# A change to a kernel

A Trainium2 kernel in raw Bass. Each change is traced through the code before it is run; then its result is given, and at the end why.

## The inputs

From the reference program:

~~~python
D_MODEL = 1024
BATCH = 1
SEQ = 1024
DEPTH = 1
DEC_BATCH = 8
DEC_SEQ = 1
PAST_LEN = 8192
PAGE_SIZE = 128
D_MLSTM = D_MODEL // 2
N_HEADS = 4
DK = D_MLSTM // N_HEADS
DV = DK
CHUNK = 128
D_CONV = D_MODEL - D_MLSTM
CONV_W = 31
D_IN = 4 * D_MLSTM + 2 * N_HEADS + 2 * D_CONV
N_GROUPS = 4
EXP_PER_GROUP = 8
N_EXPERTS = N_GROUPS * EXP_PER_GROUP
TOP_K = 2
D_EXPERT = 256
EPS = 1e-6
kernel_name = "hymba_mlstm_conformer_hiermoe_step"
_drawn_inputs = setup_inputs
def setup_inputs(seed: int = 0) -> dict:
    key = jax.random.key(seed)
    ks = jax.random.split(key, 32)
    f32 = jnp.float32
    def nrm(k, shape, scale):
        return jax.random.normal(k, shape, f32) * scale
    return {
        "x_prompt": nrm(ks[0], (BATCH, SEQ, D_MODEL), 1.0),
        "x_sample": nrm(ks[1], (DEC_BATCH, DEC_SEQ, D_MODEL), 1.0),
        "c_prompt": nrm(ks[2], (BATCH, D_MODEL), 1.0),
        "c_sample": nrm(ks[3], (DEC_BATCH, D_MODEL), 1.0),
        "state_mlstm_C": nrm(ks[4], (DEPTH, DEC_BATCH, N_HEADS, DK, DV), 0.1),
        "state_mlstm_n": nrm(ks[5], (DEPTH, DEC_BATCH, N_HEADS, DK), 0.1),
        "state_mlstm_m": nrm(ks[6], (DEPTH, DEC_BATCH, N_HEADS), 1.0),
        "cache_conv": nrm(ks[7], (DEPTH, DEC_BATCH, CONV_W - 1, D_CONV), 0.5),
        "w_ada": nrm(ks[8], (DEPTH, D_MODEL, 6 * D_MODEL), 0.5 * D_MODEL ** -0.5),
        "b_ada": nrm(ks[9], (DEPTH, 6 * D_MODEL), 0.02),
        "norm1_g": 1.0 + nrm(ks[10], (DEPTH, D_MODEL), 0.05),
        "w_in": nrm(ks[11], (DEPTH, D_MODEL, D_IN), D_MODEL ** -0.5),
        "b_igate": nrm(ks[12], (DEPTH, N_HEADS), 0.1),
        "b_fgate": 3.0 + nrm(ks[13], (DEPTH, N_HEADS), 0.5),
        "mh_norm_g": 1.0 + nrm(ks[14], (DEPTH, N_HEADS, DV), 0.05),
        "w_dw": nrm(ks[15], (DEPTH, CONV_W, 1, D_CONV), CONV_W ** -0.5),
        "b_dw": nrm(ks[16], (DEPTH, D_CONV), 0.02),
        "conv_ln_g": 1.0 + nrm(ks[17], (DEPTH, D_CONV), 0.05),
        "conv_ln_b": nrm(ks[18], (DEPTH, D_CONV), 0.02),
        "w_out": nrm(ks[19], (DEPTH, D_MODEL, D_MODEL), D_MODEL ** -0.5),
        "norm2_g": 1.0 + nrm(ks[20], (DEPTH, D_MODEL), 0.05),
        "w_grp_router": nrm(ks[21], (DEPTH, D_MODEL, N_GROUPS), D_MODEL ** -0.5),
        "b_grp_router": nrm(ks[22], (DEPTH, N_GROUPS), 0.01),
        "w_exp_router": nrm(ks[23], (DEPTH, D_MODEL, N_EXPERTS), D_MODEL ** -0.5),
        "b_exp_router": nrm(ks[24], (DEPTH, N_EXPERTS), 0.01),
        "w_gate": nrm(ks[25], (DEPTH, N_EXPERTS, D_MODEL, D_EXPERT), D_MODEL ** -0.5),
        "w_up": nrm(ks[26], (DEPTH, N_EXPERTS, D_MODEL, D_EXPERT), D_MODEL ** -0.5),
        "w_down": nrm(ks[27], (DEPTH, N_EXPERTS, D_EXPERT, D_MODEL), D_EXPERT ** -0.5),
        "final_g": 1.0 + nrm(ks[28], (D_MODEL,), 0.05),
    }
def setup_inputs(seed=0):
    import zlib
    import numpy as np
    out = dict(_drawn_inputs(seed))
    spreads = {}
    factors = {'mh_norm_g': 5.838,
     'b_dw': 6.632,
     'conv_ln_g': 6.049,
     'conv_ln_b': 8.0,
     'norm2_g': 3.067,
     'b_grp_router': 8.0,
     'b_exp_router': 8.0}
    for name, (base, spread) in spreads.items():
        noise = np.random.default_rng([zlib.crc32(name.encode()), seed]).standard_normal(out[name].shape)
        drawn = base * np.exp(spread * noise) if base else spread * noise
        out[name] = __import__('jax').numpy.asarray(drawn.astype(out[name].dtype))
    for name, factor in factors.items():
        out[name] = (out[name] * factor).astype(out[name].dtype)
    return out
~~~

## The kernel

This version passes the check below. Parts that the changes do not touch are left out, as marked.

~~~python
from contextlib import ExitStack
import concourse.bass as bass
from concourse import mybir
F32 = mybir.dt.float32
F32R = mybir.dt.float32r
BF16 = mybir.dt.bfloat16
I32 = mybir.dt.int32
ALU = mybir.AluOpType
ACT = mybir.ActivationFunctionType
AXX = mybir.AxisListType.X
P = 128
D = 1024
KD = D // P
T = 1024
NC_ = T // P
S = 8
# ... lines 17 to 22 stand in the diff
CW = 31
PAD = CW - 1
ZW = PAD + T + S
SC = PAD + T
# ... lines 27 to 29 left out
ACC = (6, 7, 6)
TURNED = (7, 6, 7)
U0, GB0, Q0, K0, V0, O0 = 0, 4, 8, 12, 16, 20
# ... lines 33 to 48 left out
NV = 80
VM, VB, VLG, VLB = 64, 68, 72, 76
AG = 2048
NAG = 6 * D // AG
MB = 6 * D // P
# ... lines 54 to 71 left out
        self.eng, self.sem, self.n = eng, sem, 0
# ... lines 73 to 77 left out
    def last(self, ins):
        self.n += 1
        ins.then_inc(self.sem, 1)
        return ins
    def wait(self):
        self.eng.wait_ge(self.sem, self.n)
def build(nc, x_prompt, x_sample, c_prompt, c_sample, C0, n0, m0, cache, w_ada, b_ada, norm1_g, w_in,
# ... lines 85 to 95 left out
    with ExitStack() as ctx:
        sems = {}
        def sem(name):
            if name not in sems:
                sems[name] = ctx.enter_context(nc.semaphore(name))
            return sems[name]
        def step(name):
            return sem("steps_" + STEP[name][0])
        def after(name):
            return STEP[name][1]
# ... lines 106 to 108 left out
        def mark():
            marks_used[0] += 1
            return marks[0:1, marks_used[0] - 1:marks_used[0]]
        def sb(scope, name, shape, dt=F32):
            return scope.enter_context(nc.sbuf_tensor(name, shape, dt))
        def both(scope, raw, lo, shape):
            place = ExitStack()
            first = sb(place, raw, shape)
            place.close()
            return first, sb(scope, lo, shape, F32R)
        ctx.enter_context(nc.allow_non_contiguous_dma(reason="vectors of 32 and 512 elements, turned"))
        ps = ctx.enter_context(nc.psum_tensor("ps", [P, 8, 512], F32))
        marks = sb(ctx, "marks", [1, 64])
        ident = sb(ctx, "ident", [P, P])
        ones = sb(ctx, "ones", [P, P])
        spread = sb(ctx, "spread", [P, 4, 32])
        ustrict = sb(ctx, "ustrict", [P, P])
        identb = sb(ctx, "identb", [P, P], BF16)
        causal = sb(ctx, "causal", [P, P], BF16)
        epst = sb(ctx, "epst", [P, 1])
        vT = sb(ctx, "vT", [P, NV])
        wdT = sb(ctx, "wdT", [P, CB, CW])
        modT = sb(ctx, "modT", [P, MB, 9])
        A1 = sb(ctx, "A1", [P, KD, 9])
        A2 = modT[:, 4 * KD:5 * KD, :]
# ... lines 134 to 139 stand in the diff
        iot = sb(ctx, "iot", [P, P])
        val = sb(ctx, "val", [P, NT, 2])
        tokid = sb(ctx, "tokid", [P, NT, 2], I32)
        none = sb(ctx, "none", [P, NOV + 2], I32)
        lists = sb(ctx, "lists", [P, MT], I32)
        glists = sb(ctx, "glists", [P, MT], I32)
        gcur = sb(ctx, "gcur", [P, 2, 1], I32)
        scur = sb(ctx, "scur", [P, 2, 1], I32)
        passed = sb(ctx, "passed", [1, 2])
        ovx = sb(ctx, "ovx", [1, NOV + 2], I32)
        nov = sb(ctx, "nov", [1, 1], I32)
# ... lines 151 to 167 left out
        wada = sb(stA, "wada", [P, 8, AG])
        c9T = sb(stA, "c9T", [P, KD, 9])
        modr = sb(stA, "modr", [P, 512])
# ... lines 171 to 174 left out
        gi = sb(stG, "gi", [H, NTOK])
        gf = sb(stG, "gf", [H, NTOK])
        gt = sb(stG, "gt", [H, NTOK])
        mrow = sb(stG, "mrow", [H, NTOK])
        brow = sb(stG, "brow", [H, NTOK])
        mprev = sb(stG, "mprev", [H, NC_])
        ghi = sb(stG, "ghi", [P, KD, 32 + H], F32R)
        glo = sb(stG, "glo", [P, KD, 32 + H], F32R)
        stG.close()
        z = sb(st1, "z", [P, NZ, ZW])
        place = ExitStack()
# ... lines 186 to 193 stand in the diff
        crow = sb(stB, "crow", [4 * PAD, 2, CB * P])
        stB.close()
        wout = sb(st1, "wout", [P, KD, D])
        wr = sb(st1, "wr", [P, KD, NR])
        rbias = sb(st1, "rbias", [P, NR])
        bcv = sb(st1, "bcv", [P, 3, D])
# ... lines 200 to 301 left out
        def gate_rows(dve, chain):
# ... lines 303 to 328 left out
            dve.memset(mark(), 0.0).then_inc(step("rows_in"), 1)
        def act_rest(act, chain):
            def signal(name):
                chain.wait()
                act.activation(mark(), epst[0:1, 0:1], ACT.Copy).then_inc(step(name) if name in STEP else sem(name), 1)
            def conv_rstd_s():
                act.wait_ge(step("csq_ps"), after("csq_ps"))
                chain(act.activation(crstd[:, T:NTOK], ps[:, 5, 0:S], ACT.Ln, bias=epst[:, :], scale=1.0 / (CB * P)))
                act.activation(mark(), epst[0:1, 0:1], ACT.Copy).then_inc(step("csq_read"), 1)
            def conv_rstd():
                act.wait_ge(step("sumsq_ps"), after("sumsq_ps"))
                chain(act.activation(crstd[:, 0:T], ps[:, MEAN:MEAN + 2, :].rearrange("p b n -> p (b n)"), ACT.Ln,
                                     bias=epst[:, :], scale=1.0 / (CB * P)))
                act.activation(crstd[:, :], crstd[:, :], ACT.Exp, scale=-0.5).then_inc(step("crstd_ready"), 1)
            def conv_swish(first, end):
                for b in range(first, end):
                    act.wait_ge(sem("conv_scaled"), b + 1)
                    chain.last(act.activation(z[:, GB0 + b, PAD:ZW], z[:, GB0 + b, PAD:ZW], ACT.Silu,
                                              scale=vT[:, VLG + b:VLG + b + 1], bias=vT[:, VLB + b:VLB + b + 1]))
# ... lines 348 to 356 left out
            def tile_stats(i, n):
# ... lines 358 to 363 left out
                act.activation(ssq[0:n, b, 1:2], ssq[0:n, b, 1:2], ACT.Exp, scale=-0.5).then_inc(sem("rstd_ready"), 1)
# ... lines 365 to 379 left out
            def sample_rstd():
                act.wait_ge(step("fold_sum_ps"), after("fold_sum_ps"))
                chain(act.activation(fsq[:, 1:2], ps[:, 4, 0:1], ACT.Ln, bias=epst[:, :], scale=1.0 / D))
                act.activation(fsq[:, 1:2], fsq[:, 1:2], ACT.Exp, scale=-0.5).then_inc(step("fold_rstd"), 1)
# ... lines 384 to 400 left out
            def from_state(c):
# ... lines 402 to 404 left out
                for h in range(H):
                    act.activation(n2s[:, h, :], ps[:, h // 2, (h % 2) * VA:(h % 2) * VA + VA], ACT.Copy,
                                   scale=rowsT[:, c, h:h + 1]).then_inc(sem("n2_ready"), 1)
            def head_rstd(c):
                act.wait_ge(sem("var_ready"), c + 1)
                chain(act.activation(lst[:, 2, :], bag[:, :, 1], ACT.Ln, bias=epst[:, :]))
                act.activation(lst[:, 3, :], lst[:, 2, :], ACT.Exp, scale=-0.5).then_inc(sem("hrstd_ready"), 1)
# ... lines 412 to 419 left out
            act.activation(vtok[:, :], ps[0:S, 1, :], ACT.Copy).then_inc(step("vtok_ready"), 1)
# ... lines 421 to 428 left out
            for c in range(1, NC_):
# ... lines 430 to 436 left out
                if c == 2:
                    act.wait_ge(step("svar_ps"), after("svar_ps"))
                    act.activation(ntok[:, :], ps[0:S * H, 5, 128:128 + DH], ACT.Copy).then_inc(step("nnew_ready"), 1)
                    chain(act.activation(sm[:, 8, :], ps[:, 5, 0:S * H], ACT.Ln, bias=epst[:, :], scale=1.0 / DH))
                    act.activation(sm[:, 8, :], sm[:, 8, :], ACT.Exp, scale=-0.5).then_inc(step("srstd_ready"), 1)
# ... lines 442 to 454 left out
            act.activation(vtok[0:H, 0:DH], ps[0:H, 0, 0:DH], ACT.Copy).then_inc(step("final_n_ready"), 1)
# ... lines 456 to 459 left out
        def rows_turned(dve, chain):
# ... lines 461 to 467 left out
            dve.memset(mark(), 0.0).then_inc(step("sB_ready"), 1)
# ... lines 469 to 473 left out
        def sample_conv(dve, chain):
# ... lines 475 to 481 left out
            dve.memset(mark(), 0.0).then_inc(step("cT_copied"), 1)
# ... lines 483 to 488 left out
            dve.memset(mark(), 0.0).then_inc(step("conv_sum"), 1)
        def out_gate(dve, chain, h):
            dve.wait_ge(sem("z_evac"), 2 + O0 + h + 1)
            chain.last(dve.tensor_scalar(z[:, O0 + h, PAD:ZW], z[:, O0 + h, PAD:ZW], vT[:, VM + h:VM + h + 1], None, ALU.mult))
        def dve_rest(dve, chain):
            def signal(name):
                chain.wait()
                dve.memset(mark(), 0.0).then_inc(step(name) if name in STEP else sem(name), 1)
# ... lines 497 to 502 left out
            for k in range(2):
                half = slice(512 * k, 512 * (k + 1))
                dve.wait_ge(sem("squares"), k + 2)
                chain(dve.tensor_tensor(z[:, U0:U0 + 2, half], z[:, U0:U0 + 2, half], z[:, U0 + 2:U0 + 4, half], ALU.add))
                dve.tensor_tensor(z[:, U0, half], z[:, U0, half], z[:, U0 + 1, half], ALU.add).then_inc(sem("squares_summed"), 1)
            dve.wait_ge(sem("z_done"), NZ + 2)
            chain(dve.memset(h2[:, 0:3 * P], 0.0))
            dve.tensor_copy(h2[:, 0:H * S * S].rearrange("p (h x) -> p h x", h=H)[:, :, 0:S * S:S + 1],
                            z[:, Q0:Q0 + H, SC:ZW]).then_inc(step("query_ready"), 1)
# ... lines 512 to 515 left out
            dve.tensor_copy(sorted_rows.rearrange("p k (i s) -> p i k s", i=3),
                            modT[:, 2 * KD:5 * KD, 1:9].rearrange("p (i k) s -> p i k s", i=3)).then_inc(step("fold_sorted"), 1)
# ... lines 518 to 603 left out
            def slot_read(k):
# ... lines 605 to 624 left out
                dve.memset(mark(), 0.0).then_inc(sem("slot_read"), 1)
# ... lines 626 to 759 left out
            dve.memset(mark(), 0.0).then_inc(step("mlstm_done"), 1)
# ... lines 761 to 786 left out
        def conv_tails(pe):
# ... lines 788 to 792 left out
            channel_sums(pe, ps[:, 6, 0:S], lambda b: z[:, GB0 + b, SC:ZW]).then_inc(step("cmean_ps"), 1)
# ... lines 794 to 799 left out
        def pe_rest(pe):
# ... lines 801 to 839 left out
            def inputs(c):
# ... lines 841 to 854 left out
                if c == 0:
                    pe.wait_ge(sem("z_evac"), NZ + 2)
# ... lines 857 to 949 left out
            def slot(k):
# ... lines 951 to 955 left out
                    mm = rank(k - 1, rows[SEQ[k - 1]])
                if k == NT:
                    mm = counts()
# ... lines 959 to 964 stand in the diff
                pe.wait_ge(sem("num_ready"), 1)
                for b in range(S):
                    for h in range(H):
                        mm = pe.matmul(ps[32 * h:32 * h + S, 5, QR], query(h, b), c0(b, h),
                                       start=(b == 0), stop=(b == S - 1), skip_group_check=True)
# ... lines 970 to 972 left out
            pe.wait_ge(sem("z_evac"), NZ + 2)
# ... lines 974 to 985 left out
            pe.transpose(ps[:, 0, 0:S * H], ntok[:, :], ident[0:S * H, 0:S * H]).then_inc(step("n0T_ps"), 1)
# ... lines 987 to 993 left out
            for c in range(1, NC_):
# ... lines 995 to 1010 left out
                if c == 2:
                    pe.wait_ge(sem("num_ready"), 2)
                    pe.wait_ge(step("ssq_ready"), after("ssq_ready"))
                    pe.transpose(ps[0:S * H, 5, 128:128 + DH], sm[:, 11, :], ident[:, :]).then_inc(step("nnew_ps"), 1)
                    pe.matmul(ps[:, 5, 0:32], ones[:, :], sm[:, 7, :], start=True, stop=True).then_inc(step("svar_ps"), 1)
# ... lines 1016 to 1022 left out
                if c == 1:
                    pe.wait_ge(step("sh_ready"), after("sh_ready"))
                    pe.matmul(ps[:, 5, 0:32], ones[:, :], sm[:, 6, :], start=True, stop=True).then_inc(step("smean_ps"), 1)
# ... lines 1026 to 1045 left out
            out_conv(NC_ - 1)
            pe.transpose(ps[0:H, 0, 0:DH], caug[:, :, DH], ident[:, :]).then_inc(step("final_n_ps"), 1)
            heads_turned(NC_ - 1)
            slot(NT - 3)
# ... lines 1050 to 1059 stand in the diff
        def gate_up_load(sp, e, s, free):
            if free is not None:
                sp.wait_ge(sem("gu_ps"), free)
            for i, w in enumerate((w_gate, w_up)):
# ... lines 1064 to 1070 left out
        def moe_loads(sp):
# ... lines 1072 to 1079 left out
            sp.dma_start(fgb[:, :], final_g.rearrange("(o n) -> o n", o=1).broadcast_to([P, D])).then_inc(sem("fg_in"), 16)
# ... lines 1081 to 1131 left out
        def moe_pool(pool, chain):
            pool.wait_ge(step("mlstm_done"), after("mlstm_done"))
            pool.memset(xg[:, :, :], 0.0).then_inc(step("xg_zero"), 1)
            def gather(b, at):
                pool.indirect_dma_start(out=xg[:, b, :], out_offset=None, in_=h2_dram,
                                        in_offset=bass.IndirectOffsetOnAxis(ap=at, axis=0),
                                        bounds_check=NTOK - 1, oob_is_err=False).then_inc(sem(f"xg_in{b}"), 16)
# ... lines 1139 to 1142 left out
            def scatter(b, at):
                pool.indirect_dma_start(out=ye_dram, in_=ysb[:, b, :], in_offset=None,
                                        out_offset=bass.IndirectOffsetOnAxis(ap=at, axis=0),
                                        bounds_check=2 * NTOK - 1, oob_is_err=False).then_inc(sem(f"ye_out{b}"), 16)
# ... lines 1147 to 1161 left out
            def late_scatter(e, b, passes, free):
# ... lines 1163 to 1166 left out
                pool.tensor_tensor(passed[0:1, 1:2], ones[0:1, 0:1], ones[0:1, 0:1], ALU.add).then_inc(sem("scur_ready"), 1)
# ... lines 1168 to 1170 left out
            with pool.Fori(QUADS, QUADS + MORE) as r:
                with pool.If(nq + QUADS > r):
                    for q in range(NS):
# ... lines 1174 to 1177 left out
                        pool.tensor_tensor(passed[0:1, 0:1], ones[0:1, 0:1], ones[0:1, 0:1], ALU.add)                            .then_inc(sem("gcur_ready"), 1)
# ... lines 1179 to 1188 left out
        def moe_act(act, chain):
            def e_hi(e, s, turn, free):
                if free is not None:
                    act.wait_ge(sem("gu_ps"), free)
                for i in range(2):
                    act.wait_ge(sem(f"{'gu'[i]}_in{s}"), turn)
                    act.activation(ehi[:, s % 2, i, :, :], eraw[:, s, i, :, :], ACT.Copy).then_inc(sem("ehi_ready"), 1)
            def d_hi(e, s, turn, free):
# ... lines 1197 to 1199 left out
                act.activation(dhi[:, s % 2, :, :], draw[:, s, :, :], ACT.Copy).then_inc(sem("dhi_ready"), 1)
# ... lines 1201 to 1265 left out
            def weighted(i):
# ... lines 1267 to 1271 left out
                act.activation(ps[0:m, 2 * b:2 * b + 2, :].rearrange("p a n -> p (a n)"), y12[0:m, t, 0, :], ACT.Copy,
                               scale=wts[0:m, 0, t:t + 1]).then_inc(sem("ya_ready"), 1)
            def scaled(i):
# ... lines 1275 to 1277 left out
                act.activation(of[0:m, t, :], of[0:m, t, :], ACT.Copy, scale=ssq[0:m, b, 1:2]).then_inc(sem("of_ready"), 1)
            act.wait_ge(sem("g2b_ready"), 2)
            weighted(0)
            for i, t in enumerate(FINAL):
# ... lines 1282 to 1287 left out
                act.activation(ssq[0:m, b, 1:2], ssq[0:m, b, 1:2], ACT.Exp, scale=-0.5).then_inc(sem("rf_ready"), 1)
                if i:
                    scaled(i - 1)
        def moe_dve(dve, chain):
            def signal(name):
                chain.wait()
                dve.memset(mark(), 0.0).then_inc(step(name) if name in STEP else sem(name), 1)
# ... lines 1295 to 1344 left out
            def x_lo(e, b):
                dve.wait_ge(sem("xhi_ready"), e + 1)
                dve.tensor_tensor(xlo[:, b, :, :], ps[:, 0:2, :].rearrange("p a (k n) -> p (a k) n", k=4),
                                  xhi[:, b, :, :].bitcast(F32), ALU.subtract).then_inc(sem("xlo_ready"), 1)
# ... lines 1349 to 1352 left out
            def t_lo(e):
                dve.wait_ge(sem("thi_ready"), e + 1)
                dve.tensor_tensor(tlo[:, :, :], ps[:, 3, 0:2 * P].rearrange("p (j n) -> p j n", j=2),
                                  thi[:, :, :].bitcast(F32), ALU.subtract).then_inc(sem("tlo_ready"), 1)
# ... lines 1357 to 1395 left out
            dve.memset(mark(), 0.0).then_inc(step("experts_done"), 1)
# ... lines 1397 to 1479 left out
        def _(sp):
            def load(dst, src, s):
                sp.dma_start(dst, src).then_inc(sem(s), 16)
            for t in range(2):
                load(xt(t), x_d[t], f"row_in{t}")
            load(c9[0:1, :], c_prompt, "c_in")
            load(c9[1:9, :], c_sample, "c_in")
            for at, n, v in ((0, MB, b_ada), (MB, KD, norm1_g), (MB + KD, KD, norm2_g), (MB + 2 * KD, H, mh_g),
                             (MB + 2 * KD + 4, CB, b_dw), (MB + 2 * KD + 8, CB, cln_g),
                             (MB + 2 * KD + 12, CB, cln_b)):
                load(vecs[at:at + n, :], v if len(v.shape) == 2 else v.rearrange("(b p) -> b p", p=P), "vec_in")
# ... lines 1491 to 1506 stand in the diff
            sp.wait_ge(step("none_ready"), after("none_ready"))
            load(over_dram.rearrange("(p r) o -> p (r o)", p=P), none[:, :], "late_in")
            load(crow[:, :, :], cache.rearrange("(g b) w c -> (b w) g c", g=2), "late_in")
            load(conv_s[:, 0:PAD - 1, :], cache[:, 1:PAD, :], "out_done")
            def w_in_load(m, u, col):
                sp.wait_ge(sem("z_done"), m * 4 + 2 * u)
                sp.dma_start(wraw[:, u, :, :], w_in_v[:, :, bass.ds(m * 512 + (col + 256 * u), 256)])\
                  .then_inc(sem(f"wraw_in{u}"), 16)
            for n in range(KD, 2 * KD):
                ada_load(n)
# ... lines 1517 to 1538 left out
            sp.wait_ge(sem("z_done"), NZ + 2)
# ... lines 1540 to 1587 left out
        def _(pool):
            chain = Chain(pool, sem("pool_chain"))
            pool.memset(ident[:, :], 0.0).then_inc(sem("pool_chain"), 1)
            pool.memset(identb[:, :], 0.0).then_inc(sem("pool_chain"), 1)
            pool.memset(causal[:, :], 0.0).then_inc(sem("pool_chain"), 1)
            pool.memset(ones[:, :], 1.0).then_inc(sem("pool_chain"), 1)
# ... lines 1594 to 1600 left out
            pool.affine_select(out=ustrict[:, :], in_=ones[:, :], compare_op=ALU.is_gt, fill=0.0, base=0,
# ... lines 1602 to 1605 left out
            pool.wait_ge(sem("consts"), 5)
            pool.wait_ge(step("iota_ready"), after("iota_ready"))
            for j in range(4):
                at = slice(32 * j, 32 * (j + 1))
# ... lines 1610 to 1620 stand in the diff
            pool.wait_ge(sem("ghi_ready"), 2)
            for i in range(2):
                pool.tensor_tensor(glo[:, :, 32 * i:32 * i + H], wgt[:, :, i * H:(i + 1) * H],
                                   ghi[:, :, 32 * i:32 * i + H].bitcast(F32), ALU.subtract)\
# ... lines 1625 to 1627 left out
        def _(act):
# ... lines 1629 to 1633 left out
            for t in range(NT):
                b, n = t % 2, rows[t]
                act.wait_ge(sem(f"row_in{t}"), 16)
                if t >= 2:
                    act.wait_ge(sem("xT_done"), t - 1)
                chain(act.activation(xn[0:n, b, :], xt(t), ACT.Square, accum_out=ssq[0:n, b, 0:1]))
# ... lines 1640 to 1652 stand in the diff
                act.wait_ge(sem(f"wraw_in{u}"), 16 * (j // 4 + 1))
                act.wait_ge(sem("z_done"), j + 1)
                act.activation(whi[:, v, :, :], wraw[:, u, :, v * P:(v + 1) * P], ACT.Copy)\
                   .then_inc(sem("whi_ready"), 1)
# ... lines 1657 to 1664 stand in the diff
                    if j + 2 < NZ:
# ... lines 1666 to 1685 stand in the diff
            mod_rows(2)
            act.wait_ge(step("gate_zeroed"), after("gate_zeroed"))
            act.wait_ge(sem("late_in"), 64)
            for i in range(2):
                act.activation(ghi[:, :, 32 * i:32 * i + H], wgt[:, :, i * H:(i + 1) * H], ACT.Copy)\
                   .then_inc(sem("ghi_ready"), 1)
# ... lines 1692 to 1697 stand in the diff
                                 bias=bf[:, :]))
            act.activation(mark(), epst[0:1, 0:1], ACT.Copy).then_inc(sem("gates_ready"), 1)
            chain(act.activation(gt[:, :], gf[:, :], ACT.Abs))
            act.preload_act_table_set(LNEXP)
            chain(act.activation(gt[:, :], gt[:, :], ACT.Exp, scale=-1.0))
            act.activation(gt[:, :], gt[:, :], ACT.Ln, bias=ones[0:H, 0:1]).then_inc(step("softplus_ready"), 1)
# ... lines 1704 to 1706 left out
            chain.last(act.activation(rows_[64:64 + H, :], rows_[64:64 + H, :], ACT.Exp, scale=-1.0))
            chain.last(act.activation(srow[:, :, :], srow[:, :, :], ACT.Exp))
            chain.wait()
            act.activation(mark(), epst[0:1, 0:1], ACT.Copy).then_inc(step("srow_ready"), 1)
# ... lines 1711 to 1715 left out
            act.activation(utail, ps[0:PAD + S, 7, :], ACT.Copy).then_inc(step("tails_ready"), 1)
# ... lines 1717 to 1722 left out
            act.activation(csq[:, :, :], z[:, GB0:GB0 + CB, SC:ZW], ACT.Square).then_inc(sem("squares"), 1)
# ... lines 1724 to 1731 left out
        def _(dve):
            chain = Chain(dve, sem("dve_chain"))
            dve.memset(fsq[:, :], 0.0)
            dve.memset(modr[:, :], 0.0).then_inc(step("modr_zero"), 1)
# ... lines 1736 to 1753 left out
            for t in range(NT):
                b, n = t % 2, rows[t]
                if t + 1 < NT:
                    xnorm(t + 1)
                dve.wait_ge(sem("xT_done"), t + 1)
# ... lines 1759 to 1804 stand in the diff
            tapped = [0] * CB
            def taps(n, blocks):
                for _ in range(n):
                    b = min(range(blocks), key=lambda b: tapped[b])
                    w = tapped[b]
                    if w == 0:
                        dve.tensor_scalar(z[:, GB0 + b, PAD:SC], z[:, U0 + b, 0:T], wdT[:, b, 0:1], vT[:, VB + b:VB + b + 1],
                                          ALU.mult, ALU.add).then_inc(sem(f"taps{b}"), 1)
                    elif w < CW:
                        dve.wait_ge(sem(f"taps{b}"), w)
                        dve.scalar_tensor_tensor(
                            out=z[:, GB0 + b, PAD:SC], in0=z[:, U0 + b, w:w + T], scalar=wdT[:, b, w:w + 1],
                            in1=z[:, GB0 + b, PAD:SC], op0=ALU.mult, op1=ALU.add).then_inc(sem(f"taps{b}"), 1)
# ... lines 1818 to 1821 left out
            dve.wait_ge(sem("z_evac"), 2 + GB0 + 1)
# ... lines 1823 to 1834 left out
            for j in range(10, NZ):
# ... lines 1836 to 1850 left out
                if j == 22:
                    dve.wait_ge(step("cmean_ps"), after("cmean_ps"))
                    chain(centre(dve, SC, ZW, ps[:, 6, 0:S]))
                    dve.memset(mark(), 0.0).then_inc(step("centred_s"), 1)
# ... lines 1855 to 1863 left out
            dve.memset(mark(), 0.0).then_inc(step("csum_ready"), 1)
            dve_rest(dve, chain)
        @block.tensor
        def _(pe):
            pe.wait_ge(sem("consts"), 5)
            for _ in range(2):
                pe.matmul(ps[0:1, 6, 0:1], ones[0:1, 0:1], ones[0:1, 0:1], start=True, stop=True)\
                  .then_inc(sem("z_done"), 1)
            pe.wait_ge(step("csilu"), after("csilu"))
            for k in range(KD):
                mm = pe.transpose(ps[:, 4, 16 * k:16 * k + 9], c9[:, k * P:(k + 1) * P], ident[0:9, 0:9])
            mm.then_inc(step("c9T_ps"), 1)
            pe.wait_ge(sem("vec_in"), 16 * 10)
            pe.transpose(ps[:, 5, 0:NV], vecs[:, :], ident[0:NV, 0:NV])
            for b in range(CB):
                mm = pe.transpose(ps[:, 5, P + 32 * b:P + 32 * b + CW], wdw[:, b * P:(b + 1) * P], ident[0:CW, 0:CW])
# ... lines 1880 to 1894 stand in the diff
            for t in range(NT):
                b, n = t % 2, rows[t]
                pe.wait_ge(sem("xn_done"), t + 1)
                if t >= 2:
                    pe.wait_ge(sem("xT_copied"), t - 1)
                for k in range(KD):
                    mm = pe.transpose(ps[:, 2 * b + k // 4, (k % 4) * P:(k % 4) * P + n], xn[0:n, b, k * P:(k + 1) * P],
# ... lines 1902 to 1931 stand in the diff
            ada_transpose(1)
            project(5, 0, 1)
            project(6, 1, 0)
            project(7, 1, 1)
            for k in range(KD):
                ada(2, k)
            rounds(CROUNDS, GROUND)
            ada_transpose(2)
# ... lines 1940 to 1950 stand in the diff
                pe.matmul(ps[:, 6, 300 + h * NC_:300 + (h + 1) * NC_], on_all(h, H), rows_[0:H, P - 1:T:P],
                          start=True, stop=True)
                mm = pe.matmul(ps[:, 7, 300 + h * 3 * S:300 + (h + 1) * 3 * S], on_all(h, H),
                               srow[:, :, :].rearrange("h f b -> h (f b)"), start=True, stop=True)
            mm.then_inc(step("rowsT_ps"), 1)
            project(16, 0, 0)
            project(17, 0, 1)
            sample_conv_turns(pe)
            project(18, 1, 0)
            project(19, 1, 1)
# ... lines 1961 to 1996 left out
~~~

## The check

Each version is built for the chip and then run in the instruction-level simulator with its race detector on. The run must end, and the outputs must be finite and agree with the reference within bounds. A version can fail by a data race, a semaphore race, a deadlock, NaN or inf, wrong values, a read of memory that it has not written, or a refusal by the build. The simulator fills memory that was never written with NaN and refuses most reads of bytes that still belong to an earlier tile. The race detector takes semaphore waits and drains, with what follows from them, as order. Queue order serves between TensorE's matmuls and transposes, except in the row-tile case below; on another engine it does not order a compute instruction's write after an earlier compute instruction's read, whatever the distance. It also counts as data races, when nothing orders them, two engines on one PSUM bank and 32-partition quadrant, reads included; two matmuls from different row tiles of one tiling mode into one bank and quadrant; and two Pool instructions in which different Q7 cores both read or both write the same 16 partitions, the cores being counted from each operand's start partition. A wait on an engine's compute instruction covers its earlier compute instructions. Most reads of SBUF or PSUM bytes last written under another tensor's name are refused, padding included.

## Change 1, to the kernel above

~~~diff
--- before.py
+++ after.py
@@ -17,6 +17,9 @@
 NT = NC_ + 1
 NTOK = T + S
 TW = NTOK // 3
+SH = NTOK
+HW_ = NTOK + 2
+CH = ((0, TW), (TW, 2 * TW), (2 * TW, HW_))
 H = 4
 DH = 128
 CB = 4
@@ -134,6 +137,7 @@
         bi = sb(ctx, "bi", [H, 1])
         bf = sb(ctx, "bf", [H, 1])
         ssq = sb(ctx, "ssq", [P, 2, 2])
+        zbias = sb(ctx, "zbias", [P, 2])
         fsq = sb(ctx, "fsq", [P, 2])
         logits = sb(ctx, "logits", [P, NT, NR])
         wts = sb(ctx, "wts", [P, 2, NT])
@@ -186,8 +190,8 @@
         xt8 = sb(place, "xt8", [P, NC_, D])
         place.close()
         stB = ExitStack()
-        hhi = sb(stB, "hhi", [P, KD, NTOK], F32R)
-        hf, hlo = both(stB, "hf", "hlo", [P, KD, NTOK])
+        hhi = sb(stB, "hhi", [P, KD, HW_], F32R)
+        hf, hlo = both(stB, "hf", "hlo", [P, KD, HW_])
         wgt = sb(stB, "wgt", [P, KD, 2 * H])
         wraw, wlo = both(stB, "wraw", "wlo", [P, 2, KD, 256])
         whi = sb(stB, "whi", [P, 2, KD, P], F32R)
@@ -959,6 +963,10 @@
                 if k >= 2:
                     mm = listed(k - 2, rows[SEQ[k - 2]])
                 mm.then_inc(sem("lg_ps"), 1)
+            def keep_clock(n):
+                for _ in range(n):
+                    pe.matmul(ps[:, 0, :], ones[:, :], ident[:, :].rearrange("p (o n) -> p o n", o=1).broadcast_to([P, 4, P]),
+                              start=True, stop=True)
             def state_queries():
                 pe.wait_ge(sem("c0_in"), 64)
                 pe.wait_ge(step("query_ready"), after("query_ready"))
@@ -1050,10 +1058,15 @@
             out_heads(NC_ - 1)
             h2_transpose(NC_ - 2, P)
             slot(NT - 2)
+            keep_clock(2)
             h2_transpose(NC_ - 1, P)
+            keep_clock(1)
             slot(NT - 1)
+            keep_clock(4)
             slot(NT)
+            keep_clock(1)
             slot(NT + 1)
+            keep_clock(3)
             moe_pe(pe)
         QUADS = NE // NS
         MORE = NOV // NS
@@ -1491,16 +1504,19 @@
             load(wdw[:, :], w_dw, "vec_in")
             load(bi[:, :], b_ig.rearrange("(h o) -> h o", o=1), "vec_in")
             load(bf[:, :], b_fg.rearrange("(h o) -> h o", o=1), "vec_in")
+            def first_load(half, k):
+                load(wada[:, k, half * D:(half + 1) * D], w_ada[k * P:(k + 1) * P, (1 - half) * D:(2 - half) * D], f"wada_in{k}")
             def ada_load(n):
                 g, k = divmod(n, KD)
-                if g:
-                    sp.wait_ge(sem("ada_used"), n - 7)
+                sp.wait_ge(sem("ada_used"), n + 1)
                 load(wada[:, k, :], w_ada[k * P:(k + 1) * P, g * AG:(g + 1) * AG], f"wada_in{k}")
             for t in range(2, NT):
                 load(xt(t), x_d[t], f"row_in{t}")
-                ada_load(t - 2)
-            ada_load(KD - 1)
+                first_load(0, t - 2)
+            first_load(0, KD - 1)
             load(wraw[:, 0, :, :], w_in_v[:, :, C0_CONV:C0_CONV + 256], "wraw_in0")
+            for k in range(KD):
+                first_load(1, k)
             load(wraw[:, 1, :, :], w_in_v[:, :, C0_CONV + 256:C0_CONV + 512], "wraw_in1")
             load(wgt[:, :, :], w_in_v[:, :, 4 * H * DH:4 * H * DH + 2 * H], "late_in")
             load(m0t[:, :], m0.rearrange("b h -> h b"), "late_in")
@@ -1610,11 +1626,7 @@
                 chain(pool.tensor_copy(spread[at, :, :],
                                             ident[at, at].rearrange("p (o n) -> p o n", o=1).broadcast_to([32, 4, 32])))
             pool.memset(mark(), 0.0).then_inc(step("spread_ready"), 1)
-            for j in range(2):
-                pool.wait_ge(sem("whi_ready"), j + 1)
-                pool.tensor_tensor(wlo[:, 0, :, j * P:(j + 1) * P], wraw[:, 0, :, j * P:(j + 1) * P],
-                                   whi[:, j, :, :].bitcast(F32), ALU.subtract).then_inc(sem("wlo_ready"), 1)
-            pool.wait_ge(sem("ada_used"), NAG * KD)
+            pool.wait_ge(sem("ada_used"), (NAG + 1) * KD)
             chain.last(pool.memset(glo[:, :, :].bitcast(F32), 0.0))
             chain(pool.memset(ghi[:, :, :].bitcast(F32), 0.0))
             pool.memset(mark(), 0.0).then_inc(step("gate_zeroed"), 1)
@@ -1640,13 +1652,17 @@
                 chain(act.activation(ssq[0:n, b, 1:2], ssq[0:n, b, 0:1], ACT.Ln, bias=epst[0:n, :], scale=1.0 / D))
                 act.activation(ssq[0:n, b, 1:2], ssq[0:n, b, 1:2], ACT.Exp, scale=-0.5).then_inc(sem("rstd_ready"), 1)
             def mod_rows(g):
-                act.wait_ge(sem("ada_used"), KD * (g + 1))
-                if g == 0:
-                    act.wait_ge(step("modr_zero"), after("modr_zero"))
-                else:
-                    act.wait_ge(sem("modT_ps"), g)
+                act.wait_ge(sem("ada_used"), KD * (g + 2))
+                act.wait_ge(sem("modT_ps"), g + 1)
                 for j in range(4):
                     act.activation(modr[32 * j:32 * j + 9, :], ps[32 * j:32 * j + 9, ACC[g], :], ACT.Copy)\
+                       .then_inc(sem("modr_ready"), 1)
+            def first_rows(half):
+                act.wait_ge(sem("ada_used"), KD * (half + 1))
+                act.wait_ge(step("modr_zero"), after("modr_zero"))
+                for j in range(4):
+                    act.activation(modr[32 * j:32 * j + 9, 256 * half:256 * (half + 1)],
+                                   ps[32 * j:32 * j + 9, ACC[0], 256 * half:256 * (half + 1)], ACT.Copy)\
                        .then_inc(sem("modr_ready"), 1)
             def hi(j):
                 u, v = (j // 2) % 2, j % 2
@@ -1657,8 +1673,9 @@
             def evac(j):
                 v = j % 2
                 act.wait_ge(sem("z_done"), j + 3)
+                chain(act.activation(zbias[:, v:v + 1], ps[:, 3 * v + 2, TW:TW + 1], ACT.Copy))
                 act.activation(z[:, j, PAD:ZW].rearrange("p (c n) -> p c n", c=3), ps[:, 3 * v:3 * v + 3, 0:TW],
-                               ACT.Sigmoid if GB0 <= j < Q0 or j >= O0 else ACT.Copy).then_inc(sem("z_evac"), 1)
+                               ACT.Sigmoid if GB0 <= j < Q0 or j >= O0 else ACT.Identity, bias=zbias[:, v:v + 1]).then_inc(sem("z_evac"), 1)
             def blocks(first, end):
                 for j in range(first, end):
                     evac(j)
@@ -1666,20 +1683,15 @@
                         hi(j + 2)
             for _ in range(2):
                 act.activation(mark(), epst[0:1, 0:1], ACT.Copy).then_inc(sem("z_evac"), 1)
-            mod_rows(0)
+            first_rows(0)
             hi(0)
             hi(1)
-            def h_odd(k):
-                act.activation(hf[:, k, 0:T], hf[:, k, 0:T], ACT.Identity, scale=A1[:, k, 0:1], bias=modT[:, k, 0:1])\
-                   .then_inc(sem("hf_odd"), 1)
-            def h_hi(k):
-                act.wait_ge(sem("hf_odd" if k % 2 else "hf_even"), k // 2 + 1)
-                act.activation(hhi[:, k, :], hf[:, k, :], ACT.Copy).then_inc(sem("hhi_done"), 1)
             act.wait_ge(step("A1_ready"), after("A1_ready"))
-            for k in range(0, KD, 2):
-                h_odd(k + 1)
-                h_hi(k)
-                h_hi(k + 1)
+            for k in range(KD):
+                act.activation(hhi[:, k, 0:T], hf[:, k, 0:T], ACT.Copy, scale=A1[:, k, 0:1]).then_inc(sem("hhi_done"), 1)
+            first_rows(1)
+            act.wait_ge(sem("h_rest"), 1)
+            act.activation(hhi[:, :, T:HW_], hf[:, :, T:HW_], ACT.Copy).then_inc(sem("hhi_done"), 1)
             blocks(0, 4)
             mod_rows(1)
             blocks(4, 8)
@@ -1692,6 +1704,8 @@
             blocks(8, 12)
             act.wait_ge(step("gates_ps"), after("gates_ps"))
             act.wait_ge(sem("vec_in"), 16 * 10)
+            chain(act.activation(bi[:, :], ps[0:H, 2, TW:TW + 1], ACT.Identity, bias=bi[:, :]))
+            chain(act.activation(bf[:, :], ps[32:32 + H, 2, TW:TW + 1], ACT.Identity, bias=bf[:, :]))
             act.activation(gi[:, :].rearrange("h (c n) -> h c n", c=3), ps[0:H, 0:3, 0:TW], ACT.Identity,
                            bias=bi[:, :]).then_inc(sem("gates_ready"), 1)
             chain(act.activation(gf[:, :].rearrange("h (c n) -> h c n", c=3), ps[32:32 + H, 0:3, 0:TW], ACT.Identity,
@@ -1759,46 +1773,61 @@
                 dve.tensor_copy(hf[:, :, t * P:t * P + n],
                                 ps[:, 2 * b:2 * b + 2, :].rearrange("p a (k n) -> p (a k) n", k=4)[:, :, 0:n])\
                    .then_inc(sem("xT_copied"), 1)
+            def first_modulation(half):
+                to = (1 - half) * KD
+                dve.wait_ge(sem("modT_ps"), half + 1)
+                dve.tensor_tensor(
+                    modT[:, to:to + KD, :].rearrange("p (j q) r -> p j q r", j=4),
+                    ps[:, TURNED[0], 256 * half:256 * (half + 1)].rearrange("p (q j r) -> p j q r", q=2, j=4)[:, :, :, 0:9],
+                    vT[:, to:to + KD].rearrange("p (j q o) -> p j q o", j=4, o=1).broadcast_to([P, 4, 2, 9]),
+                    ALU.add).then_inc(sem("modT_done"), 1)
+                dve.wait_ge(sem("modT_done"), half + 1)
             def modulation(g):
-                dve.wait_ge(sem("modT_ps"), g + 1)
+                dve.wait_ge(sem("modT_ps"), g + 2)
                 dve.tensor_tensor(
                     modT[:, 16 * g:16 * g + 16, :].rearrange("p (j q) r -> p j q r", j=4),
                     ps[:, TURNED[g], :].rearrange("p (q j r) -> p j q r", q=4, j=4)[:, :, :, 0:9],
                     vT[:, 16 * g:16 * g + 16].rearrange("p (j q o) -> p j q o", j=4, o=1).broadcast_to([P, 4, 4, 9]),
                     ALU.add).then_inc(sem("modT_done"), 1)
-                dve.wait_ge(sem("modT_done"), g + 1)
+                dve.wait_ge(sem("modT_done"), g + 2)
             def norm_factor(a, sc, nrm):
                 chain(dve.scalar_tensor_tensor(
                     out=a[:, :, :], in0=modT[:, sc:sc + KD, :], scalar=1.0,
                     in1=vT[:, nrm:nrm + KD].rearrange("p (k o) -> p k o", o=1).broadcast_to([P, KD, 9]),
                     op0=ALU.add, op1=ALU.mult))
             chain.wait()
-            modulation(0)
+            first_modulation(0)
             norm_factor(A1, KD, MB)
             dve.wait_ge(sem("xT_copied"), NT)
-            hs = hf[:, :, T:NTOK]
-            chain(dve.tensor_tensor(hs, hs, A1[:, :, 1:9], ALU.mult))
-            dve.tensor_tensor(hs, hs, modT[:, 0:KD, 1:9], ALU.add).then_inc(step("A1_ready"), 1)
-            def h_even(k):
-                hp = hf[:, k, 0:T]
-                dve.tensor_scalar(hp, hp, A1[:, k, 0:1], modT[:, k, 0:1], ALU.mult, ALU.add).then_inc(sem("hf_even"), 1)
+            dve.memset(mark(), 0.0).then_inc(step("A1_ready"), 1)
             def h_lo(k):
                 dve.wait_ge(sem("hhi_done"), k + 1)
-                dve.tensor_tensor(hlo[:, k, :], hf[:, k, :], hhi[:, k, :].bitcast(F32), ALU.subtract)\
+                dve.scalar_tensor_tensor(out=hlo[:, k, 0:T], in0=hf[:, k, 0:T], scalar=A1[:, k, 0:1],
+                                         in1=hhi[:, k, 0:T].bitcast(F32), op0=ALU.mult, op1=ALU.subtract)\
+                   .then_inc(sem("hlo_done"), 1)
+            def h_rest():
+                first_modulation(1)
+                hs = hf[:, :, T:NTOK]
+                shift = modT[:, 0:KD, 0:1]
+                chain.last(dve.memset(hf[:, :, SH + 1:HW_], 0.0))
+                chain.last(dve.tensor_copy(hf[:, :, SH:SH + 1], shift))
+                chain(dve.tensor_tensor(hs, hs, A1[:, :, 1:9], ALU.mult))
+                chain(dve.tensor_tensor(hs, hs, modT[:, 0:KD, 1:9], ALU.add))
+                chain(dve.tensor_tensor(hs, hs, shift.broadcast_to([P, KD, S]), ALU.subtract))
+                dve.memset(mark(), 0.0).then_inc(sem("h_rest"), 1)
+                dve.wait_ge(sem("hhi_done"), KD + 1)
+                dve.tensor_tensor(hlo[:, :, T:HW_], hf[:, :, T:HW_], hhi[:, :, T:HW_].bitcast(F32), ALU.subtract)\
                    .then_inc(sem("hlo_done"), 1)
             def lo(j):
                 u, v = (j // 2) % 2, j % 2
                 dve.wait_ge(sem("whi_ready"), j + 1)
                 dve.tensor_tensor(wlo[:, u, :, v * P:(v + 1) * P], wraw[:, u, :, v * P:(v + 1) * P],
                                   whi[:, v, :, :].bitcast(F32), ALU.subtract).then_inc(sem("wlo_ready"), 1)
-            h_even(0)
-            for k in range(2, KD, 2):
-                h_even(k)
-                h_lo(k - 2)
-                h_lo(k - 1)
-            h_lo(KD - 2)
-            h_lo(KD - 1)
-            dve.wait_ge(sem("wlo_ready"), 2)
+            lo(0)
+            lo(1)
+            for k in range(KD):
+                h_lo(k)
+            h_rest()
             def glu(b):
                 dve.wait_ge(sem("z_evac"), 2 + GB0 + b + 1)
                 chain(dve.tensor_tensor(z[:, U0 + b, PAD:ZW], z[:, U0 + b, PAD:ZW], z[:, GB0 + b, PAD:ZW], ALU.mult))
@@ -1880,15 +1909,27 @@
             mm.then_inc(step("vT_ps"), 1)
             pe.wait_ge(step("c9T_ready"), after("c9T_ready"))
             def ada(g, k):
-                pe.wait_ge(sem(f"wada_in{k}"), 16 * (g + 1))
-                if g and k == 0:
-                    pe.wait_ge(sem("modT_done"), g)
+                pe.wait_ge(sem(f"wada_in{k}"), 16 * (g + 2))
+                if k == 0:
+                    pe.wait_ge(sem("modT_done"), g + 1)
                 for j in range(4):
                     mm = pe.matmul(ps[32 * j:32 * j + 9, ACC[g], :], c9T[:, k, :], wada[:, k, j * 512:(j + 1) * 512],
                                    start=(k == 0), stop=(k == KD - 1), skip_group_check=True)
                 mm.then_inc(sem("ada_used"), 1)
+            def ada_first(half, k):
+                pe.wait_ge(sem(f"wada_in{k}"), 16 * (half + 1))
+                for j in range(4):
+                    mm = pe.matmul(ps[32 * j:32 * j + 9, ACC[0], 256 * half:256 * (half + 1)], c9T[:, k, :],
+                                   wada[:, k, half * D + j * 256:half * D + (j + 1) * 256],
+                                   start=(k == 0), stop=(k == KD - 1), skip_group_check=True)
+                mm.then_inc(sem("ada_used"), 1)
+            def first_transpose(half):
+                pe.wait_ge(sem("modr_ready"), 4 * half + 4)
+                for q in (2 * half, 2 * half + 1):
+                    mm = pe.transpose(ps[:, TURNED[0], q * P:(q + 1) * P], modr[:, q * P:(q + 1) * P], ident[:, :])
+                mm.then_inc(sem("modT_ps"), 1)
             def ada_transpose(g):
-                pe.wait_ge(sem("modr_ready"), 4 * g + 4)
+                pe.wait_ge(sem("modr_ready"), 4 * g + 8)
                 for q in range(4):
                     mm = pe.transpose(ps[:, TURNED[g], q * P:(q + 1) * P], modr[:, q * P:(q + 1) * P], ident[:, :])
                 mm.then_inc(sem("modT_ps"), 1)
@@ -1902,30 +1943,61 @@
                                       ident[0:n, 0:n])
                 mm.then_inc(sem("xT_done"), 1)
                 if t < KD:
-                    ada(0, t)
-            ada_transpose(0)
-            def products(whi_k, wlo_k, bank, n, lo_waits):
+                    ada_first(0, t)
+            first_transpose(0)
+            def products(whi_k, wlo_k, bank, n):
                 for k in range(KD):
                     for i, (w, h) in enumerate(((whi_k, hhi), (wlo_k, hhi), (whi_k, hlo))):
                         first, last = k == 0 and i == 0, k == KD - 1 and i == 2
-                        if lo_waits and i == 0:
-                            pe.wait_ge(sem("hhi_done"), k + 1)
-                        if lo_waits and i == 2:
-                            pe.wait_ge(sem("hlo_done"), k + 1)
-                        for c in range(3):
-                            mm = pe.matmul(ps[0:n, bank + c, 0:TW], w(k), h[:, k, c * TW:(c + 1) * TW], start=first, stop=last)
+                        for c, (a, b) in enumerate(CH):
+                            mm = pe.matmul(ps[0:n, bank + c, 0:b - a], w(k), h[:, k, a:b], start=first, stop=last)
                 return mm
+            def first_pair():
+                def part(v, k, i, chunks):
+                    w = wlo[:, 0, k, v * P:(v + 1) * P] if i == 1 else whi[:, v, k, :]
+                    h = hlo if i == 2 else hhi
+                    for c in chunks:
+                        a, b = CH[c]
+                        mm = pe.matmul(ps[:, 3 * v + c, 0:b - a], w, h[:, k, a:b], start=(k == 0 and i == 0), stop=(k == KD - 1 and i == 2))
+                    return mm
+                for k in range(KD):
+                    if k == 5:
+                        for n in range(KD):
+                            ada_first(1, n)
+                    if k == 7:
+                        first_transpose(1)
+                    pe.wait_ge(sem("hhi_done"), k + 1)
+                    for v in range(2):
+                        if k == 0:
+                            pe.wait_ge(sem("whi_ready"), v + 1)
+                        part(v, k, 0, (0, 1))
+                    for v in range(2):
+                        if k == 0:
+                            pe.wait_ge(sem("wlo_ready"), v + 1)
+                        part(v, k, 1, (0, 1))
+                    pe.wait_ge(sem("hlo_done"), k + 1)
+                    for v in range(2):
+                        part(v, k, 2, (0, 1))
+                pe.wait_ge(sem("hhi_done"), KD + 1)
+                pe.wait_ge(sem("hlo_done"), KD + 1)
+                for v in range(2):
+                    for k in range(KD):
+                        for i in range(3):
+                            mm = part(v, k, i, (2,))
+                    mm.then_inc(sem("z_done"), 1)
             def project(j, u, v):
                 pe.wait_ge(sem("whi_ready"), j + 1)
                 pe.wait_ge(sem("wlo_ready"), j + 1)
                 pe.wait_ge(sem("z_evac"), j + 1)
-                products(lambda k: whi[:, v, k, :], lambda k: wlo[:, u, k, v * P:(v + 1) * P], 3 * v, P, (u, v) == (0, 0))\
+                products(lambda k: whi[:, v, k, :], lambda k: wlo[:, u, k, v * P:(v + 1) * P], 3 * v, P)\
                     .then_inc(sem("z_done"), 1)
             def rounds(first, end):
                 with pe.Fori(first, end) as m:
                     for q in range(4):
                         project(m * 4 + q, q // 2, q % 2)
-            rounds(0, 1)
+            first_pair()
+            project(2, 1, 0)
+            project(3, 1, 1)
             for k in range(KD):
                 ada(1, k)
             project(4, 0, 0)
@@ -1940,11 +2012,11 @@
             pe.wait_ge(sem("ghi_ready"), 2)
             pe.wait_ge(sem("glo_ready"), 2)
             pe.wait_ge(sem("z_evac"), 4 * GROUND + 1)
-            products(lambda k: ghi[:, k, :], lambda k: glo[:, k, :], 0, 32 + H, False).then_inc(step("gates_ps"), 1)
+            products(lambda k: ghi[:, k, :], lambda k: glo[:, k, :], 0, 32 + H).then_inc(step("gates_ps"), 1)
             pe.wait_ge(sem("gates_ready"), 2)
             rounds(GROUND, GROUND + 1)
             pe.wait_ge(step("srow_ready"), after("srow_ready"))
-            pe.wait_ge(sem("modT_done"), NAG)
+            pe.wait_ge(sem("modT_done"), NAG + 1)
             for c in range(NC_):
                 pe.transpose(ps[:, 6 + c // 4, (c % 4) * 72:(c % 4) * 72 + 68], rows_[:, c * P:(c + 1) * P], ident[0:68, 0:68])
             for h in range(H):
~~~

### Trace

1. Hunks in order.
 - Constants: `TW = 1032/3 = 344`, `SH = 1032`, `HW_ = 1034`, `CH` widths 344, 344, 346.
 - New `zbias [P,2]`. `hhi`, `hf`/`hlo` widen by 2 columns (64 B per partition each).
 - `keep_clock`: PE matmuls into PSUM bank 0, called in the tail.
 - SP: `first_load(half, k)` splits ada group 0, both halves on `wada_in{k}`; `ada_load` waits `ada_used >= n+1`.
 - Pool: the two `wlo` subtractions leave; `ada_used` wait becomes 32.
 - ACT: `first_rows`, `zbias` in `evac`, scaled `hhi`, `h_rest` part, `bi`/`bf` folded with bank 2 column 344.
 - DVE: `first_modulation`, `h_lo` fused with scale, `h_rest`, `lo(0)`, `lo(1)`.
 - PE: `ada_first`, `first_transpose`, `first_pair`, chunked `products`; `modT_done` wait becomes `NAG + 1`.

2. Arithmetic of the shift. Prompt columns now hold `x*A1`, sample columns `x*A1s + shift_s - shift_prompt`, column 1032 the prompt shift, column 1033 zero. After the product, PSUM column 344 of the third bank holds W^T·shift, added back as `bias=zbias`. Both kinds of column come out as before. Chunk 3 is 346 ≤ 512 fp32, one bank. `bi` and `bf` get the same term.

3. Names over shared bytes. `hlo` lies on `hf`. `h_lo(k)` reads `hf[:, k, 0:T]` and writes `hlo[:, k, 0:T]` elementwise, after `hhi_done >= k+1`. `h_rest` touches only columns T and up, still last written as `hf`; 1032 and 1033 are written by the copy and the memset before ACT reads them under `h_rest`. Nothing unwritten is read.

4. Is `zbias[:, v]` overwritten while an earlier evacuation reads it? `evac(j)` reads it and increments `z_evac`; `project(j+2)` waits `z_evac >= j+3`, and `evac(j+2)` waits `z_done >= j+5`. The path through PE orders the write. The read after write is covered by `chain(...)`.

5. Counts of group 0 and later. `ada_used`: 8 after half 0, 16 after half 1, 24, 32. `first_rows(0)` waits 8, `first_rows(1)` 16, `mod_rows(1)` 24, `mod_rows(2)` 32, Pool 32. `modr_ready` goes 4, 8, 12, 16; the transposes wait 4, 8, 12, 16. `modT_ps` and `modT_done` end at 4 = `NAG + 1`. All agree.

6. Can `first_pair` lock up? At k=5 PE issues eight `ada_first(1, n)`, needing only DMAs. At k=7 it waits `modr_ready >= 8`; ACT reaches `first_rows(1)` after its eight `hhi` copies, which need only `A1_ready`. DVE reaches `h_rest` after `h_lo(7)`, then needs `modT_ps >= 2`. PE's final waits, 9 and 9, are met by the two tails. No cycle.

7. PSUM in that stretch. `ada_first(1, 0)` writes bank 6, which ACT read in `first_rows(0)`; PE waited `modr_ready >= 4`. `first_transpose(1)` writes bank 7, which DVE read in `first_modulation(0)`; `A1_ready`, then `hhi_done`, orders that. Banks 0-5 hold one accumulation group each. For `v=0`, `z_done` becomes 3 and ACT reads banks 0-2 while PE finishes in bank 5. `hi(2)` overwrites `whi[:, 0]` only after `z_done >= 3`. Clean.

8. Removed Pool work: its waits were `whi_ready` 1 and 2. `lo(0)` and `lo(1)` on DVE carry them, and `w_in_load(1, 0, ...)` waits `z_done >= 4`, after both `v` parts have used `wlo[:, 0]`.

9. The loads of `wada`. Old line: `if g: sp.wait_ge(sem("ada_used"), n - 7)` before reusing `wada_in{k}`, so the second DMA on a semaphore was issued only after PE had consumed the first. New SP order: `first_load(0, 0)` … `first_load(0, 7)`, `load(wraw[:, 0...])`, then `for k in range(KD): first_load(1, k)`. Does any wait stand between `first_load(0, k)` and `first_load(1, k)`? None; `load` only issues. For k=7 one DMA lies between the two.

10. The consumer: `ada_first(0, k)` executes `pe.wait_ge(sem(f"wada_in{k}"), 16 * (half + 1))`, so 16, while up to 32 increments can be outstanding. The Trainium skill's page on DMA bandwidth and descriptors says that completion is not FIFO per issuing engine and that two DMAs in flight on one semaphore let the wait pass before the earlier one has landed. For k=7, increments of half 1 can therefore meet the wait meant for columns 0:1024. Nothing PE does at half 0 gates half 1's issue. The same holds for all eight semaphores.

11. Does another line close it? Destinations are disjoint (`half * D`), so the two writes do not clash; only the meaning of 16 is lost. The `>= 32` wait at half 1 is sound, and `ada_load(8)` waits `ada_used >= 9`, so the third load is ordered. Other printed loads avoid the pattern: `row_in{t}` is one per tile, and `late_in` and `vec_in` are waited at their full 64 and 160. The half-0 wait is the exception.

12. `keep_clock` writes all of bank 0, with a 512-element moving operand from `ident` against `ones`, both long written. Which engine still reads bank 0 at those places depends on lines left out, so no finding rests on it. Operand legality elsewhere: `ACT.Copy` with a per-partition scale is already used for `n2s`; `Identity` takes the bias.

13. Weighing. The arithmetic, counts and banks close. The shared `wada_in{k}` with a partial wait does not; it is structural, present on every schedule, and sits at the start of the program. The wait at 16 can be met by either DMA's increments, so a semaphore race is forecast ahead of the stale read of `wada` behind it. The remaining doubt is whether the detector takes same-queue DMA increments as ordered; the unseen readers of bank 0 rank below.

Verdict before the run: it fails with a semaphore race (chance of passing: 24 in 100).

### Result

The version failed with a semaphore race.

~~~text
SemaphoreRace: SP (I-82) increments semaphore 105:wada_in0 from 16 to 32 and is not ordered after PE (I-4653)'s wait for it >= 16, which can be met by SP (I-67) (incremented it to 16) and also by this update: on hardware the wait may pass after either.
~~~

## Trying a fix

Steps 9 and 10 found this: SP's I-67 and I-82 are the half 0 and half 1 loads on `wada_in0`, and PE's I-4653 is the half 0 wait at 16. Half 1 needs its own semaphore, waited at its full 128; this cures all eight `wada_in{k}` and keeps the early issue.

~~~diff
--- before.py
+++ after.py
@@ -1506,5 +1506,6 @@
             load(bf[:, :], b_fg.rearrange("(h o) -> h o", o=1), "vec_in")
             def first_load(half, k):
-                load(wada[:, k, half * D:(half + 1) * D], w_ada[k * P:(k + 1) * P, (1 - half) * D:(2 - half) * D], f"wada_in{k}")
+                load(wada[:, k, half * D:(half + 1) * D], w_ada[k * P:(k + 1) * P, (1 - half) * D:(2 - half) * D],
+                     "wada_rest" if half else f"wada_in{k}")
             def ada_load(n):
                 g, k = divmod(n, KD)
@@ -1910,5 +1911,5 @@
             pe.wait_ge(step("c9T_ready"), after("c9T_ready"))
             def ada(g, k):
-                pe.wait_ge(sem(f"wada_in{k}"), 16 * (g + 2))
+                pe.wait_ge(sem(f"wada_in{k}"), 16 * (g + 1))
                 if k == 0:
                     pe.wait_ge(sem("modT_done"), g + 1)
@@ -1918,5 +1919,8 @@
                 mm.then_inc(sem("ada_used"), 1)
             def ada_first(half, k):
-                pe.wait_ge(sem(f"wada_in{k}"), 16 * (half + 1))
+                if half:
+                    pe.wait_ge(sem("wada_rest"), 16 * KD)
+                else:
+                    pe.wait_ge(sem(f"wada_in{k}"), 16)
                 for j in range(4):
                     mm = pe.matmul(ps[32 * j:32 * j + 9, ACC[0], 256 * half:256 * (half + 1)], c9T[:, k, :],
~~~

Each `wada_in{k}` now counts 16, 32, 48. Its second load waits for `ada_used` at 9 or more, after PE's wait at 16. The eight half 1 loads meet one full-count wait, 128, with no later increment. One semaphore is added, and all eight loads are issued without a wait on PE, so no cycle arises. The chief remaining risk is `keep_clock`, whose bank 0 may have unprinted readers. Chance of passing: 77 in 100.

The patched version passed the check.

The run confirms the repair on this check; a chip did not run it. The patch cures the fault: half 1 no longer counts on `wada_in{k}`. It gives up an overlap, as `ada_first(1, 0)` now waits for all eight half 1 loads. The one semaphore waited at 128 is not the only cure: a semaphore for each half 1 load, waited at 16, would meet the rule too and keep that overlap, if the kernel has eight semaphores to spare. The try's guess that `keep_clock` may meet unprinted readers of bank 0 was not borne out here.

## Why change 1 failed

The rule behind the message: an increment that a wait for at least a count did not count, but that could also meet that wait, must be ordered after that wait, or after the increments that it counted. Issue order on SP gives neither. Before the change one group 0 load stood on each semaphore, and the next waited for `ada_used` at `n - 7`. By the Trainium skill's page on DMA bandwidth and descriptors a chip could be harmed too: PE could multiply `wada` bytes not yet landed.

The trace in hindsight. The forecast was right, and steps 9 and 10 decided it.

Step 9 is false in one count: "For k=7 one DMA lies between the two." Between `first_load(0, 7)` and `first_load(1, 7)` stand the `wraw_in0` load and `first_load(1, 0)` to `first_load(1, 6)`, eight DMAs. The finding does not depend on it.

The result settles step 13's doubt: this check does not take two DMAs issued in order by SP as ordered increments. Step 12 left the readers of bank 0 open because their lines are left out; the patched version keeps `keep_clock` and passes the check.

To carry over. When several DMAs count on one semaphore, check each wait below the full total: a DMA on that semaphore that the wait does not count must be issued only after that wait has passed, or after the increments that it counts have arrived, or use a semaphore of its own. Issue order on one queue gives no such order.
